# A change to a kernel

A Trainium2 kernel in raw Bass. Each change is traced through the code before it is run; then its result is given, and at the end why.

## The inputs

From the reference program:

~~~python
D_MODEL = 1024
BATCH = 1
SEQ = 256
DEPTH = 2
N_BRANCH = 4
MIX_W = D_MODEL // N_BRANCH
HEAD_DIM = 64
CONV_A_K = 31
NA_HEADS = MIX_W // HEAD_DIM
NA_ROWS = 8
NA_COLS = 16
GRID_W = 64
DIL_HEADS = MIX_W // HEAD_DIM
DIL_PAIRS = ((128, 1), (512, 4), (2048, 16))
SWA_Q_HEADS = MIX_W // HEAD_DIM
SWA_KV_HEADS = SWA_Q_HEADS // 2
SWA_WINDOW = 128
Q_BLOCK = 128
ROPE_THETA = 500000.0
ROPE_DIMS = HEAD_DIM // 4
D_FF = 2816
FFN_CONV_K = 3
EPS = 1e-6
NEG_INF = -1e30
IN_SIZES = (
    N_BRANCH * D_MODEL,
    2 * MIX_W,
    3 * NA_HEADS * HEAD_DIM,
    3 * DIL_HEADS * HEAD_DIM,
    SWA_Q_HEADS * HEAD_DIM,
    2 * SWA_KV_HEADS * HEAD_DIM,
)
N_IN = sum(IN_SIZES)
IN_SPLITS = [int(s) for s in np.cumsum(IN_SIZES)[:-1]]
DEPTH_2 = 1
CHUNK = 128
SSD_INNER = D_MODEL
SSD_HEADDIM = 64
SSD_HEADS = SSD_INNER // SSD_HEADDIM
SSD_GROUPS = 2
SSD_STATE = 128
SSD_CONV = 4
SSD_CONV_DIM = SSD_INNER + 2 * SSD_GROUPS * SSD_STATE
LRU_WIDTH = D_MODEL
LRU_BLOCKS = 4
def setup_inputs(seed=0):
    out = dict(first_inputs(seed))
    for name, value in second_inputs(seed + 1).items():
        if name != "x":
            out[name + "_2"] = value
    return out
def setup_inputs(seed=0):
    import zlib
    import numpy as np
    out = dict(_drawn_inputs(seed))
    spreads = {}
    factors = {'g_mix': 3.23,
     'gate_b': 8.0,
     'a_conv_b': 4.246,
     'a_ln_g': 3.628,
     'a_ln_b': 8.0,
     'na_qn': 8.0,
     'na_kn': 8.0,
     'na_rpb': 3.077,
     'dil_qn': 8.0,
     'dil_kn': 8.0,
     'swa_qn': 8.0,
     'swa_kn': 8.0,
     'swa_sink': 8.0,
     'ffn_conv_b': 4.457,
     'norm_mix_2': 3.556,
     'ssd_conv_b_2': 5.661,
     'ssd_norm_2': 29.068,
     'lru_conv_b_2': 8.386,
     'lru_b_a_2': 35.22,
     'lru_b_i_2': 50.322,
     'norm_ffn_2': 14.743,
     'ffn_conv_b_2': 21.062,
     'norm_final_2': 23.243,
     'ssd_d_2': 64.0}
    for name, (base, spread) in spreads.items():
        noise = np.random.default_rng([zlib.crc32(name.encode()), seed]).standard_normal(out[name].shape)
        drawn = base * np.exp(spread * noise) if base else spread * noise
        out[name] = __import__('jax').numpy.asarray(drawn.astype(out[name].dtype))
    for name, factor in factors.items():
        out[name] = (out[name] * factor).astype(out[name].dtype)
    return out
~~~

## The kernel

This version passes the check below. Parts that the changes do not touch are left out, as marked.

~~~python
from contextlib import ExitStack, contextmanager
import numpy as np
import concourse.bass as bass
from concourse import mybir
F32 = mybir.dt.float32
F32R = mybir.dt.float32r
ALU = mybir.AluOpType
ACT = mybir.ActivationFunctionType
AX = mybir.AxisListType.X
P = 128
T = 256
D = 1024
CH = D // P
DEPTH = 2
EPS = 1e-6
# ... lines 16 to 28 stand in the diff
UNITS1 = 4 + QKT + VT + 4 * CH + 2 * CH + 3 * FF1
UNITS_BEFORE = 4 + QKT + VT
PAD1 = -UNITS1 % RING
# ... lines 32 to 35 left out
BRANCH_ORDER = [*BRANCH_AT[:LAG + 1]] + [k for c in range(CH - LAG - 1) for k in (OUT_AT[c], BRANCH_AT[c + LAG + 1])] + [*OUT_AT[CH - LAG - 1:]]
PIECES = [
# ... lines 38 to 40 left out
def columns(widths):
    at, out = 0, {}
    for name, w in widths:
        out[name] = at
# ... lines 45 to 51 stand in the diff
FF2 = 3072 // P
RET_PARTS = [(), (), (0, 1), (2, 3), (4,), (5,), (6,), (7,)]
UNITS2 = CH + SSD_T + 1 + 4 + CH + CH + CH + CH + CH + 3 * 2 * CH + CH + 3 * FF2
W15 = T + T // 2
P2, NP2 = columns([("g_mix", CH), ("g_ffn", CH), ("g_out", CH), ("ssd_conv", 5 * SSD_T), ("dt_bias", 1), ("a_log", 1),
                   ("ssd_d", CH), ("ssd_g", CH), ("lru_conv", 5 * CH), ("b_a", CH), ("b_i", CH), ("lam", CH),
                   ("ffn", 4 * FF2)])
K2, NK2 = columns([("perm", P), ("cos", T), ("sin", T), ("causal", W15), ("decay", RET_H * W15),
# ... lines 60 to 67 stand in the diff
        self.eng, self.name, self.per_trip, self.found = eng, name, per_trip, found
        self.n, self.loops, self.n_loops, self.last = {}, [], 0, None
    def value(self, sem, role, back=0):
        v = self.n.get((sem.name, role), 0) - back
        for reg, loop in self.loops:
            per = self.per_trip.get((loop, sem.name, role), 0)
            if per:
                v = reg * per + v
        return v
    def skip(self, sem, k=1, role="wait"):
        self.n[(sem.name, role)] = self.n.get((sem.name, role), 0) + k * STEP.get(sem.name, 1)
    def next(self, sem, k=1, role="wait"):
        self.skip(sem, k, role)
        return self.value(sem, role)
    def inc(self, sem, k=1):
        self.skip(sem, k, "made")
        self.last = sem
        return k * STEP.get(sem.name, 1)
    def made(self, sem, back=0):
        return self.value(sem, "made", back)
# ... lines 88 to 91 left out
        before = dict(self.n)
# ... lines 93 to 100 left out
def program(nc, t, per_trip, found, blocks=3):
    with ExitStack() as ctx:
        def sb(name, n, dt=F32):
            return ctx.enter_context(nc.sbuf_tensor(name, [P, n], dt))
        def signal(name, step=1):
            sem = ctx.enter_context(nc.semaphore(name))
            STEP[sem.name] = step
            return sem
        raw = [sb(f"raw{s}", D) for s in range(RING)]
        w_hi = [sb(f"w_hi{s}", D, F32R) for s in range(RING)]
        w_lo = [sb(f"w_lo{s}", D, F32R) for s in range(RING)]
        both = sb("both", 2 * CH * T, F32R)
        h_hi, h_lo = (both, 0), (both, 1)
        y_hi, y_lo = sb("y_hi", 2 * CH * T, F32R), sb("y_lo", 2 * CH * T, F32R)
        f_hi, f_lo = sb("f_hi", 2 * T, F32R), sb("f_lo", 2 * T, F32R)
        zero = sb("zero", T, F32R)
        x = sb("x", 2 * D)
# ... lines 118 to 124 stand in the diff
        A2R, _ = columns([("v", 2 * D), ("y", CH * T), ("p", 2 * W15)])
        arena = sb("arena", max(NA1, NA2))
        rows, rstd = sb("rows", T), sb("rstd", T)
        small = sb("small", 64)
        pre = sb("pre", 4 * T)
        mixf = sb("mixf", 2 * T)
        prm = sb("prm", max(NP1, NP2))
        psum = ctx.enter_context(nc.psum_tensor("psum", [P, 8 * 512], F32))
        def a1(name, lo, n):
            return arena[:, A1[name] + lo:A1[name] + lo + n]
        def a2(name, lo, n, parts=P, table=A2):
            lo = lo + table[name]
            return arena[0:parts, lo:lo + n] if isinstance(lo, int) else arena[0:parts, bass.ds(lo, n)]
        def ar(name, lo, n, parts=P):
            return a2(name, lo, n, parts, A2R)
        def c2(name, lo, n, parts=P):
            return a2("consts", K2[name] + lo, n, parts)
        def p2(name, lo=0, n=1, parts=P):
            lo = lo + P2[name]
            return prm[0:parts, lo:lo + n] if isinstance(lo, int) else prm[0:parts, bass.ds(lo, n)]
        def seg(h):
# ... lines 146 to 151 stand in the diff
            return buf[:, half * D + lo:half * D + lo + n]
        def slot(s):
            return bank(4 + s, 0, T)
        def turned_chunk(c, lo=0, n=T):
# ... lines 156 to 163 left out
        ident, ones, ones256 = (common[:, K0[n]:K0[n] + P] for n in ("ident", "ones", "ones256"))
        def part_of(buf, c, lo, n):
            whole, part = buf
            return whole[:, (2 * c + part) * T + lo:(2 * c + part) * T + lo + n]
        def chunk(buf, c, n=1):
# ... lines 169 to 173 left out
        unit_done = signal("unit_done")
        slot_free = signal("slot_free")
        act_free = signal("act_free")
        x_in = [signal(f"x_in{q}", 16) for q in range(4)]
        loaded, consts1_full = signal("loaded", 16), signal("consts1_full", 16)
        params_full = signal("params_full", 16)
        bias_full = signal("bias_full", 16)
        init = signal("init")
        vec, act_own = signal("vec"), signal("act_own")
        gate_done = signal("gate_done")
        acc_done = signal("acc_done")
        x_ready, sq_ready, stat_ready = signal("x_ready"), signal("sq_ready"), signal("stat_ready")
        turned_in, diag_ready, part_ready, turned = (signal(n) for n in ("turned_in", "diag_ready", "part_ready", "turned"))
# ... lines 187 to 194 stand in the diff
        yhi_ready, ylo_ready = signal("yhi_ready"), signal("ylo_ready")
        mixf_ready = signal("mixf_ready")
        fhi_ready, flo_ready = signal("fhi_ready"), signal("flo_ready")
# ... lines 198 to 221 left out
        def _(sp):
# ... lines 223 to 227 left out
            for s in range(RING):
                sp.dma_start(raw[s][:, :], t["units"][s]).then_inc(raw_full[s], d.inc(raw_full[s]))
            def load(index, s):
                sp.wait_ge(hi_ready, d.next(hi_ready))
                sp.wait_ge(lo_ready, d.next(lo_ready))
                unit = t["units"][index] if isinstance(index, int) else t["units"][bass.ds(index, 1)].rearrange("a p c -> p (a c)")
# ... lines 234 to 281 left out
        def _(act):
            d = Desk(act, "act", per_trip, found)
            units_hi = [0]
            def high(n=1):
                for _ in range(n):
                    if not d.loops and d.n.get((hi_ready.name, "made"), 0) >= total_units:
                        return
                    s = units_hi[0] % RING
                    units_hi[0] += 1
                    act.wait_ge(raw_full[s], d.next(raw_full[s]))
                    act.wait_ge(unit_done, d.next(unit_done, 1, "slot"))
                    act.activation(w_hi[s][:, :], raw[s][:, :], ACT.Copy).then_inc(hi_ready, d.inc(hi_ready))
# ... lines 294 to 322 left out
            def copy_low(k):
                src, dst = low_part(k)
                act.activation(dst, src, ACT.Copy).then_inc(low_out, d.inc(low_out))
            def exps(p, h):
# ... lines 327 to 329 left out
                for r in range(2):
                    last = act.activation(bank(h, r * T, T), bank(h, r * T, T), ACT.Exp,
                                          bias=small[:, c + 2 + r:c + 3 + r], accum_out=small[:, c + 4 + r:c + 5 + r])
                if q_tile >= SWA_TILE:
                    head = q_tile - SWA_TILE + 2 * h
                    last = act.activation(small[:, c + 6:c + 8], small[:, c + 2:c + 4], ACT.Exp,
                                          bias=prm[:, P1["sink"] + head:P1["sink"] + head + 1])
                last.then_inc(exp_ready, d.inc(exp_ready))
            def turned_scores(h):
                act.wait_ge(pt_ready, d.next(pt_ready))
                act.activation(a1("pts", h * 512, 512), bank(2), ACT.Copy).then_inc(pts_ready, d.inc(pts_ready))
            def y_high(p):
                act.wait_ge(o_ready, d.next(o_ready))
                act.activation(chunk(y_hi, PIECES[p][4]), bank(3, T, T), ACT.Copy).then_inc(yhi_ready, d.inc(yhi_ready))
            d.skip(unit_done, RING)
            act.wait_ge(init, d.next(init))
            for layer in range(DEPTH):
                def load_params1():
                    act.dma_start(prm[:, :], t["params1"][layer])\
                        .then_inc(params_full, d.inc(params_full))
                    if layer == 0:
                        high()
# ... lines 352 to 361 stand in the diff
                for k in range(2):
# ... lines 363 to 396 stand in the diff
                    gate_tiles[0] += 1
# ... lines 398 to 406 stand in the diff
                    if p == LN_AT + 1:
                        act.wait_ge(hf_ready, d.next(hf_ready))
                        act.activation(a1("sg", 0, 2 * T), a1("conv", 0, 2 * T), ACT.Square).then_inc(sq_ready, d.inc(sq_ready))
                    if p == LN_AT + 2:
                        act.wait_ge(var_ready, d.next(var_ready))
                        act.activation(rows[:, :], bank(3, 0, T), ACT.Copy).then_inc(var_out, d.inc(var_out))
                    if not more:
                        act.activation(rows[:, :], rows[:, :], ACT.Sqrt, bias=small[:, 60:61]).then_inc(sd_ready, d.inc(sd_ready))
# ... lines 415 to 425 left out
                    else:
                        for k in range(2):
                            act.wait_ge(hf_ready, d.next(hf_ready))
                            act.activation(a1("sg", k * T, T), a1("conv", k * T, T), ACT.Silu,
                                           bias=prm[:, P1["ln_b"] + k:P1["ln_b"] + k + 1]).then_inc(act_own, d.inc(act_own))
                        act.wait_ge(d.last, d.made(d.last))
                        act.activation(chunk(y_hi, 0, 2), a1("sg", 0, 2 * T), ACT.Copy).then_inc(yhi_ready, d.inc(yhi_ready))
# ... lines 433 to 483 left out
            def next_slot():
                slots[0] += 1
                return (slots[0] - 1) % RING
# ... lines 487 to 692 left out
        def _(pe):
            d = Desk(pe, "pe", per_trip, found)
            n_units, n_slots = [0], [0]
            def next_slot():
                s = n_slots[0] % RING
                n_slots[0] += 1
                return s
            def mm3(out, hi, lo, r_hi, r_lo, start, stop, **kw):
                pe.matmul(out, hi, r_hi, start=start, stop=False, **kw)
                pe.matmul(out, lo, r_hi, start=False, stop=False, **kw)
                return pe.matmul(out, hi, r_lo, start=False, stop=stop, **kw)
            def blocks_of(w, k):
                return w[:, k * P:(k + 1) * P]
            def unit():
                s = n_units[0] % RING
                n_units[0] += 1
                pe.wait_ge(lo_ready, d.next(lo_ready))
                return s
            def linear_unit(src_hi, src_lo, first=None, free=slot_free):
                s = unit()
                o = slot(next_slot())
                if free is not None:
                    pe.wait_ge(free, d.next(free))
                for c in range(CH):
                    if first is not None:
                        pe.wait_ge(first, d.next(first))
                    last = mm3(o, blocks_of(w_hi[s], c), blocks_of(w_lo[s], c), chunk(src_hi, c), chunk(src_lo, c),
                               c == 0, c == CH - 1)
                last.then_inc(unit_done, d.inc(unit_done))
            def up_unit(first=None):
                s = unit()
                k = next_slot()
                pe.wait_ge(slot_free, d.next(slot_free))
# ... lines 726 to 732 left out
            def value_part(part):
                s = unit()
                if part == 0:
                    pe.wait_ge(slot_free, d.next(slot_free, 2))
                    pair[:] = [next_slot(), next_slot()]
                for half in range(2):
                    for c in range(CH // 2):
                        at = part * (CH // 2) + c, half * P, P
                        last = mm3(slot(pair[half]), part_of(h_hi, *at), part_of(h_lo, *at),
# ... lines 742 to 757 stand in the diff
                    last = mm3(bank(2 * half + g), hi[:, at:at + P], lo[:, at:at + P],
                               w_hi[s][:, g * 512:(g + 1) * 512], w_lo[s][:, g * 512:(g + 1) * 512],
# ... lines 760 to 782 left out
            def turn_norm():
                pe.wait_ge(slot_free, d.value(slot_free, "wait", -RING))
# ... lines 785 to 792 left out
            def scores(p):
                q_tile, k_tile = PIECES[p][:2]
                for h in range(2):
                    lo, hi = h * HD, (h + 1) * HD
                    for r in range(2):
                        at = A1["qk"] + q_tile * T + r * P
                        ak = A1["qk"] + k_tile * T
                        last = pe.matmul(bank(h, r * T, T), arena[lo:hi, at:at + P], arena[lo:hi, ak:ak + T],
                                         start=True, stop=True)
                    last.then_inc(s_ready, d.inc(s_ready))
# ... lines 803 to 844 left out
            for layer in range(DEPTH):
                turn_norm()
# ... lines 847 to 902 stand in the diff
                    turn_scores(p, 1)
                    if more:
                        scores(p + 1)
                    fill()
# ... lines 907 to 919 left out
                    if p in (LN_AT, LN_AT + 1):
                        pe.wait_ge(yhi_ready, d.value(yhi_ready, "wait", -1))
                        pe.wait_ge(ylo_ready, d.value(ylo_ready, "wait", -1))
# ... lines 923 to 1153 left out
        def _(dve):
# ... lines 1155 to 1224 left out
                        dve.tensor_scalar(small[:, c + 2:c + 4], small[:, c:c + 2], prm[:, P1["sink"] + head:P1["sink"] + head + 1], -1.0, ALU.max, ALU.mult)\
# ... lines 1226 to 1228 left out
            def weights(p, h):
# ... lines 1230 to 1235 left out
                dve.reciprocal(small[:, c + 4:c + 6], small[:, c + 4:c + 6]).then_inc(vec, d.inc(vec))
                dve.wait_ge(d.last, d.made(d.last))
                dve.tensor_tensor(a1("sc", (2 * (p % 2) + h) * 512, 512).rearrange("p (r k) -> p r k", r=2), bank(h).rearrange("p (r k) -> p r k", r=2),
                                  small[:, c + 4:c + 6].to_broadcast([P, 2, T]), ALU.mult).then_inc(sc_ready, d.inc(sc_ready))
# ... lines 1240 to 1245 left out
            dve.memset(a1("u", 0, 2 * (T + TAPS - 1)), 0.0).then_inc(vec, d.inc(vec))
            dve.memset(small[:, 60:61], EPS).then_inc(init, d.inc(init))
            dve.sem_inc(slot_free, RING)
# ... lines 1249 to 1258 left out
            for layer in range(DEPTH):
                norm(P1["g_mix"], new_params=True)
                for k in range(2):
                    dve.wait_ge(sg_ready, d.next(sg_ready))
                    lo = k * (T + TAPS - 1) + TAPS // 2
                    dve.tensor_tensor(a1("u", lo, T), slot(k), a1("sg", k * T, T), ALU.mult)\
                        .then_inc(slot_free if k else vec, d.inc(slot_free if k else vec, RING if k else 1))
                dve.wait_ge(slot_free, d.made(slot_free))
                d.skip(unit_done, RING + QKT + VT + 4 * CH)
                taps = iter(range(TAPS))
                def conv_taps(n):
                    for _ in range(n):
# ... lines 1271 to 1306 stand in the diff
                conv_taps(3)
                weights(0, 1)
                conv_taps(TAPS)
                for p in range(len(PIECES)):
                    if p + 1 < len(PIECES):
                        softmax_scores(p + 1)
                    else:
                        dve.wait_ge(sd_ready, d.next(sd_ready))
                        dve.reciprocal(rstd[:, :], rows[:, :]).then_inc(vec, d.inc(vec))
# ... lines 1316 to 1328 left out
                    if p == LN_AT:
                        dve.wait_ge(mean_ready, d.next(mean_ready))
# ... lines 1331 to 1337 stand in the diff
                    gat = a1("gates", c * 4 * T, 4 * T)
                    part = a1("sc", b * 512, 512)
                    dve.wait_ge(unit_done, d.next(unit_done))
                    dve.scalar_tensor_tensor(part, gat[:, 0:512], 1.0, one, ALU.add, ALU.mult).then_inc(vec, d.inc(vec))
                    dve.scalar_tensor_tensor(two, gat[:, 512:1024], 1.0, two, ALU.add, ALU.mult).then_inc(vec, d.inc(vec))
                    dve.wait_ge(d.last, d.made(d.last))
                    dve.tensor_tensor(part[:, T:2 * T], two[:, T:2 * T], part[:, T:2 * T], ALU.add).then_inc(vec, d.inc(vec))
                    dve.tensor_tensor(two[:, 0:T], two[:, 0:T], part[:, 0:T], ALU.add).then_inc(vec, d.inc(vec))
                    dve.wait_ge(d.last, d.made(d.last))
                    dve.tensor_tensor(two[:, 0:T], two[:, 0:T], part[:, T:2 * T], ALU.add).then_inc(mixf_ready, d.inc(mixf_ready))
# ... lines 1348 to 1351 left out
                    dve.sem_inc(slot_free, d.inc(slot_free, 2))
# ... lines 1353 to 1360 left out
                def ffn(j, b):
                    at = (lambda k, o: prm[:, bass.ds(j * 8 + (P1["ffn"] + 4 * k + o), 1)])
                    buf = [pre[:, (2 * b + k) * T:(2 * b + k + 1) * T] for k in range(2)]
# ... lines 1364 to 1392 left out
            def next_slot():
                slots[0] += 1
                return (slots[0] - 1) % RING
# ... lines 1396 to 1488 left out
                dve.tensor_copy(a2("qk", b * T, T), slot(s)).then_inc(slot_free, d.inc(slot_free))
# ... lines 1490 to 1497 left out
                dve.tensor_copy(a2("qk", (RING + q) * T, T), slot(s)).then_inc(slot_free, d.inc(slot_free))
# ... lines 1499 to 1565 left out
                dve.tensor_tensor(a2("qk", c * T, T), a2("qk", c * T, T), c2("cos", 0, T), ALU.mult)\
                    .then_inc(vec, d.inc(vec))
                dve.tensor_tensor(tmp, bank(1 + c % 3, 0, T), c2("sin", 0, T), ALU.mult)\
                    .then_inc(vec, d.inc(vec))
                dve.wait_ge(d.last, d.made(d.last))
                dve.tensor_tensor(a2("qk", c * T, T), a2("qk", c * T, T), tmp, ALU.add)\
# ... lines 1572 to 1636 left out
                shifted_taps(chunk(pre, b), s, "ffn", j, 4, 3, cg_ready)
# ... lines 1638 to 1659 left out
def constants():
    q = np.arange(T)
    common = np.zeros((P, NK0), np.float32)
    common[:, K0["ident"]:K0["ident"] + P] = np.eye(P)
    common[:, K0["ones"]:K0["ones"] + P] = 1.0 / D
# ... lines 1665 to 1686 stand in the diff
    swa = np.where(np.abs(diff) <= 128, 0.0, NEG)
    for name, m in (("dil", dil), ("swa", swa)):
        k1[:, K1[name]:K1[name] + 2 * T] = m.reshape(2, P, T).transpose(1, 0, 2).reshape(P, 2 * T)
    return common, k1
def cols(w, order):
    w = w[:, order]
    return w.reshape(CH, P, -1, P).transpose(2, 1, 0, 3).reshape(-1, P, D)
# ... lines 1694 to 1699 stand in the diff
    return v.reshape(-1, P).T
def interleave(*parts):
    return np.stack(parts, 1).reshape(-1, *parts[0].shape[1:])
# ... lines 1703 to 1709 left out
def block1_layout(a):
    units, params, bias = [], [], []
# ... lines 1712 to 1717 left out
    swa_heads = np.concatenate([np.arange(64) + 64 * h for h in (0, 2, 1, 3)])
    for l in range(DEPTH):
        w = a["w_in"][l]
# ... lines 1721 to 1729 stand in the diff
        wo = rows_of(a["w_out"][l])
        units.append(np.stack(lag2([(u,) for u in wb], wo)))
        up = cols(a["w_up"][l], np.arange(2 * 2816))
# ... lines 1733 to 1736 left out
        def put(name, m):
            p[:, P1[name]:P1[name] + m.shape[1]] = m
        put("g_mix", per_part(a["g_mix"][l]))
        put("g_ffn", per_part(a["g_ffn"][l]))
        put("gate_b", per_part(a["gate_b"][l].reshape(-1)[gate_order]))
        cw = a["a_conv_w"][l]
        put("conv_w", np.concatenate([cw[:, :P].T, cw[:, P:].T], 1))
# ... lines 1744 to 1751 stand in the diff
        put("ffn", ff.transpose(3, 2, 1, 0).reshape(P, FF1 * 8))
# ... lines 1753 to 1759 stand in the diff
    part, q = np.arange(P), np.arange(T)
    k[part ^ 1, K2["perm"] + part] = 1.0
    inv = np.float32(1.0) / (np.float32(10000.0) ** np.linspace(0.0, 1.0, 64, dtype=np.float32))
    ang = q.astype(np.float32)[None, :] * inv[part // 2][:, None]
# ... lines 1764 to 1774 left out
def block2_layout(a):
    w = a["w_in_2"][0]
    o = np.cumsum([0, 1024, 1536, 16, 1024, 1024, 512, 512, 1024, 1024, 3072])
    z, xbc, dt, ly, lx, qk, v, g, gates = (cols(w, np.arange(lo, hi)) for lo, hi in (
# ... lines 1779 to 1788 left out
    units = [lx, dt, xbc, interleave(lru, qk[:4]), qk[4:], ly, gb[1], v, z, g, gb[0], gb[2], wo, ff]
    p = np.zeros((P, NP2), np.float32)
    def put(name, m):
        p[:m.shape[0], P2[name]:P2[name] + m.shape[1]] = m
# ... lines 1793 to 1806 left out
    put("ffn", taps(a["ffn_conv_w_2"][0], a["ffn_conv_b_2"][0]))
# ... lines 1808 to 1812 left out
    units, params1, bias1 = block1_layout(a)
    units2, params2 = block2_layout(a)
    units += units2
    common, k1 = constants()
# ... lines 1817 to 1830 left out
~~~

## The check

Each version is built for the chip and then run in the instruction-level simulator with its race detector on. The run must end, and the outputs must be finite and agree with the reference within bounds. A version can fail by a data race, a semaphore race, a deadlock, NaN or inf, wrong values, a read of memory that it has not written, or a refusal by the build. The simulator fills memory that was never written with NaN and refuses most reads of bytes that still belong to an earlier tile.

## Change 1, to the kernel above

~~~diff
--- before.py
+++ after.py
@@ -16,13 +16,13 @@
 NEG = -1e30
 RING = 4
 HD = 64
+ROPE = 16
 NG1 = 4
 QKT = 11
 VT = 5
 TAPS = 31
 FF1 = 2816 // P
-TAPS_BESIDE = (2, 3, 3, 3, 1, 1, 1, 1, 1, 1, 1)
-K_TILES = ((2, 3), (6, 7), (10,))
+GROUP_TILES = (4, 4, 3)
 LAG = 3
 LN_AT = 2
 SCALE = 0.125
@@ -45,7 +45,7 @@
         at += w
     return out, at
 P1, NP1 = columns([("g_mix", CH), ("g_ffn", CH), ("gate_b", 4 * CH), ("conv_w", 2 * TAPS), ("conv_b", 2),
-                   ("ln_g", 2), ("ln_b", 2), ("qk_g", QKT), ("sink", 4), ("ffn", 8 * FF1)])
+                   ("ln_g", 2), ("ln_b", 2), ("sink", 4), ("ffn", 8 * FF1)])
 SSD_T = 12
 HEADS, GROUPS = 16, 2
 RET_H = 4
@@ -60,8 +60,7 @@
                    ("sel", HEADS * P), ("hot", 2 * RET_H * RET_H)])
 NSOFT = 2 * HEADS + CH
 K0, NK0 = columns([("ident", P), ("ones", P), ("ones256", P)])
-K1, NK1 = columns([("hstat", QKT * 2 * QKT), ("hsel", QKT * P), ("perm", P), ("cos", T), ("sin", T),
-                   ("dil", 2 * T), ("swa", 2 * T)])
+K1, NK1 = columns([("cos", 2 * ROPE), ("sin", 2 * ROPE), ("dil", 2 * T), ("swa", 2 * T)])
 STEP = {}
 class Desk:
     def __init__(self, eng, name, per_trip, found):
@@ -118,7 +117,7 @@
         common = sb("common", NK0)
         A1, NA1 = columns([("gates", 4 * CH * T), ("qk", QKT * T), ("v", 2 * VT * P), ("u", 2 * (T + TAPS - 1)),
                            ("conv", 2 * T), ("sg", 2 * T), ("sc", 4 * 2 * T), ("pts", 2 * 2 * T),
-                           ("consts", NK1), ("bias", 4 * 2 * T)])
+                           ("consts", NK1), ("bias", 4 * 2 * T), ("gain", 6 * HD)])
         A2, NA2 = columns([("xb", CH * T), ("r", CH * T), ("i", CH * T), ("qk", CH * T), ("xbc", SSD_T * T),
                            ("xdt", 2 * D), ("cb", GROUPS * W15), ("seg", 3 * W15), ("dt", 2 * T), ("tab", 4 * HEADS),
                            ("merged", CH * T), ("consts", NK2)])
@@ -146,6 +145,15 @@
             return a2("seg", h % 4 * W15, W15) if h % 4 < 3 else pre[:, 0:W15]
         def ck(name, lo, n, parts=P):
             return arena[0:parts, A1["consts"] + K1[name] + lo:A1["consts"] + K1[name] + lo + n]
+        def group_bank(g, half):
+            return bank(4 + 2 * (g % 2) + half)
+        def group_squares(g):
+            heads = 2 * GROUP_TILES[g]
+            return a1("gates", 16 * T, 1024).rearrange("p (r h d) -> p r h d", r=2, d=HD)[:, :, 0:heads]
+        def group_tokens(g, half, lo, n):
+            return a1("gates", 20 * T + g % 2 * 1024 + half * 512 + lo, n)
+        def head_factors(buf, g):
+            return buf[:, 0:4 * QKT].rearrange("p (r h) -> p r h", r=2)[:, :, 8 * g:8 * g + 2 * GROUP_TILES[g]]
         def bank(b, lo=0, n=512):
             return psum[:, b * 512 + lo:b * 512 + lo + n]
         def tok(buf, half, lo=0, n=D):
@@ -187,8 +195,9 @@
         low_out, sum_ready = signal("low_out"), signal("sum_ready")
         sd_ready, rest_ready, hf_ready = signal("sd_ready"), signal("rest_ready"), signal("hf_ready")
         hhi_ready, hlo_ready = signal("hhi_ready"), signal("hlo_ready")
-        sg_ready, qc_ready, qr_ready = signal("sg_ready"), signal("qc_ready"), signal("qr_ready")
-        bc_ready, qn_ready, pm_ready, rope_ready = (signal(n) for n in ("bc_ready", "qn_ready", "pm_ready", "rope_ready"))
+        sg_ready, gain_ready = signal("sg_ready"), signal("gain_ready")
+        qsq_ready, qsum_ready, qsd_ready, kn_ready, qt_ready, qk_ready = (
+            signal(n) for n in ("qsq_ready", "qsum_ready", "qsd_ready", "kn_ready", "qt_ready", "qk_ready"))
         conv_ready, mean_ready, var_ready, var_out = (signal(n) for n in ("conv_ready", "mean_ready", "var_ready", "var_out"))
         s_ready, negm_ready, exp_ready, sc_ready = (signal(n) for n in ("s_ready", "negm_ready", "exp_ready", "sc_ready"))
         pt_ready, pts_ready, o_ready = (signal(n) for n in ("pt_ready", "pts_ready", "o_ready"))
@@ -352,10 +361,8 @@
                 norm(load_params1, P1["g_mix"], 2 if layer else 3, True)
                 act.activation(prm[:, P1["gate_b"]:P1["gate_b"] + 4 * CH], prm[:, P1["gate_b"]:P1["gate_b"] + 4 * CH], ACT.Copy, scale=0.5)\
                     .then_inc(act_own, d.inc(act_own))
-                q_gains = prm[:, P1["qk_g"]:P1["qk_g"] + 12].rearrange("p (a b) -> p a b", b=4)[:, :, 0:2]
-                act.activation(q_gains, q_gains, ACT.Copy, scale=SCALE).then_inc(act_own, d.inc(act_own))
                 act.wait_ge(d.last, d.made(d.last))
-                act.dma_start(a1("bias", 0, 4 * 2 * T), t["bias1"][layer])\
+                act.dma_start(a1("bias", 0, 4 * 2 * T + 6 * HD), t["bias1"][layer])\
                     .then_inc(bias_full, d.inc(bias_full))
                 high()
                 d.skip(unit_done, 2)
@@ -363,34 +370,48 @@
                     high()
                     act.wait_ge(unit_done, d.next(unit_done))
                     act.activation(a1("sg", k * T, T), slot(2 + k), ACT.Sigmoid).then_inc(sg_ready, d.inc(sg_ready))
-                for k in range(QKT):
+                q_gains = a1("gain", 0, 6 * HD).rearrange("p (a b d) -> p a b d", a=3, b=2)[:, :, 0]
+                act.wait_ge(bias_full, d.next(bias_full))
+                act.activation(q_gains, q_gains, ACT.Copy, scale=SCALE).then_inc(gain_ready, d.inc(gain_ready))
+                act.activation(small[:, 57:58], small[:, 60:61], ACT.Sqrt)
+                def squares(g):
+                    act.wait_ge(unit_done, d.next(unit_done, 4))
+                    for half in range(2):
+                        act.activation(a1("gates", 16 * T + half * 512, GROUP_TILES[g] * P), group_bank(g, half)[:, 0:GROUP_TILES[g] * P], ACT.Square)\
+                            .then_inc(qsq_ready, d.inc(qsq_ready))
+                def roots(g):
+                    act.wait_ge(qsum_ready, d.next(qsum_ready))
+                    act.activation(head_factors(rows, g), head_factors(rows, g), ACT.Sqrt, scale=1.0 / HD, bias=small[:, 60:61])\
+                        .then_inc(qsd_ready, d.inc(qsd_ready))
+                def queries(g):
+                    act.wait_ge(kn_ready, d.next(kn_ready))
+                    for half in range(2):
+                        last = act.activation(group_tokens(g, half, 0, 2 * P), group_bank(g, half)[:, 0:2 * P], ACT.Copy)
+                        if GROUP_TILES[g] < 4:
+                            last = act.activation(a1("v", (half * VT + VT - 1) * P, P), group_bank(g, half)[:, 3 * P:4 * P], ACT.Copy)
+                    last.then_inc(act_free, d.inc(act_free, 2))
+                def turned_tiles(b, j, n):
+                    act.wait_ge(qt_ready, d.next(qt_ready))
+                    act.activation(a1("qk", j * T, n * T), bank(b, 0, n * T), ACT.Copy).then_inc(qk_ready, d.inc(qk_ready))
+                high(4)
+                for g in range(3):
+                    squares(g)
+                    high(2)
+                    roots(g)
+                    if g:
+                        turned_tiles(0, 4 * g - 4, 2)
+                        turned_tiles(1, 4 * g - 2, 2)
                     high()
-                    act.wait_ge(unit_done, d.next(unit_done))
-                    act.activation(a1("gates", (8 + k) * T, T), slot(k % RING), ACT.Square)
-                    act.activation(a1("qk", k * T, T), slot(k % RING), ACT.Copy, scale=prm[:, P1["qk_g"] + k:P1["qk_g"] + k + 1])\
-                        .then_inc(qc_ready, d.inc(qc_ready))
-                def values(j):
-                    act.wait_ge(unit_done, d.next(unit_done, 2))
-                    for half in range(2):
-                        act.activation(a1("v", (half * VT + 2 * j) * P, 2 * P), slot((QKT + 2 * j + half) % RING), ACT.Copy)\
-                            .then_inc(act_free, d.inc(act_free))
-                high()
-                act.activation(small[:, 57:58], small[:, 60:61], ACT.Sqrt)
-                high()
-                act.wait_ge(stat_ready, d.next(stat_ready))
-                act.activation(rows[:, 0:4 * QKT], bank(0, 0, 4 * QKT), ACT.Sqrt, bias=small[:, 60:61])\
-                    .then_inc(sd_ready, d.inc(sd_ready))
+                    queries(g)
+                    high()
                 act.activation(small[:, 62:63], small[:, 60:61], ACT.Exp)
-                values(0)
-                high()
-                high()
-                values(1)
+                act.wait_ge(unit_done, d.next(unit_done, 4))
+                for half in range(2):
+                    last = act.activation(a1("v", half * VT * P, 4 * P), group_bank(3, half), ACT.Copy)
+                last.then_inc(act_free, d.inc(act_free, 2))
                 high()
                 exps(0, 0)
-                act.wait_ge(unit_done, d.next(unit_done))
-                v = a1("v", 0, 2 * VT * P).rearrange("p (h c) -> p h c", h=2)[:, :, (VT - 1) * P:VT * P]
-                act.activation(v, slot((QKT + VT - 1) % RING).rearrange("p (h c) -> p h c", h=2), ACT.Copy)\
-                    .then_inc(act_free, d.inc(act_free))
+                turned_tiles(2, 8, 2)
                 gate_tiles = [0]
                 def gate():
                     g = gate_tiles[0]
@@ -398,9 +419,9 @@
                     act.wait_ge(unit_done, d.next(unit_done))
                     act.activation(a1("gates", g * T, T), slot((UNITS_BEFORE + g) % RING), ACT.Tanh, scale=0.5,
                                    bias=prm[:, P1["gate_b"] + g:P1["gate_b"] + g + 1]).then_inc(act_free, d.inc(act_free))
-                high()
+                gate()
                 exps(0, 1)
-                gate()
+                turned_tiles(2, 10, 1)
                 for p in range(len(PIECES)):
                     more = p + 1 < len(PIECES)
                     high()
@@ -742,16 +763,6 @@
                                    w_hi[s][:, c * T:(c + 1) * T], w_lo[s][:, c * T:(c + 1) * T],
                                    part == 0 and c == 0, part == 1 and c == CH // 2 - 1)
                 last.then_inc(unit_done, d.inc(unit_done))
-            def value_unit():
-                s = unit()
-                o = slot(next_slot())
-                pe.wait_ge(act_free, d.next(act_free))
-                for half in range(2):
-                    for c in range(CH):
-                        at = c, half * P, P
-                        last = mm3(o[:, half * P:(half + 1) * P], part_of(h_hi, *at), part_of(h_lo, *at),
-                                   blocks_of(w_hi[s], c), blocks_of(w_lo[s], c), c == 0, c == CH - 1)
-                last.then_inc(unit_done, d.inc(unit_done))
             def token_rows(s, hi, lo, c, half, final=False, first=False):
                 at = c * T + half * P
                 for g in range(2):
@@ -847,56 +858,47 @@
                 linear_unit(h_hi, h_lo, hlo_ready)
                 for _ in range(3):
                     linear_unit(h_hi, h_lo)
-                def statistic(j):
-                    pe.wait_ge(qc_ready, d.next(qc_ready))
+                def group_unit(g, part):
+                    s = unit()
+                    if part == 0:
+                        free = slot_free if g < 2 else act_free
+                        pe.wait_ge(free, d.next(free, 2))
+                        next_slot(), next_slot()
                     for half in range(2):
-                        last = pe.matmul(bank(0, half * 2 * QKT + 2 * j, 2), a1("gates", (8 + j) * T + half * P, P),
-                                         ck("hstat", j * 2 * QKT + 2 * j, 2), start=True, stop=True)
-                    return last
-                def partner(j):
-                    pe.matmul(bank(1 + j % 2, 0, T), ck("perm", 0, P), a1("qk", j * T, T), start=True, stop=True)\
-                        .then_inc(pm_ready, d.inc(pm_ready))
-                def beside_tile(j):
-                    last = statistic(j)
-                    if j >= 6:
-                        pe.wait_ge(rope_ready, d.next(rope_ready))
-                    if j >= 4:
-                        partner(j)
-                    return last
-                def spread():
-                    for n, tiles in enumerate(K_TILES):
-                        for k, j in enumerate(tiles):
-                            for half in range(2):
-                                for h in range(2):
-                                    at = half * 2 * QKT + 2 * j + h
-                                    last = pe.matmul(bank(n, k * T + half * P, P)[h * HD:(h + 1) * HD, :], rstd[:, at:at + 1].to_broadcast([P, HD]),
-                                                     ident, start=True, stop=True)
-                        last.then_inc(bc_ready, d.inc(bc_ready))
-                for j in range(QKT):
-                    linear_unit(h_hi, h_lo, free=None if 4 <= j < 8 else slot_free)
-                    if j == 0:
-                        pe.wait_ge(consts1_full, 16)
-                    else:
-                        beside_tile(j - 1)
-                value_part(0)
-                statistic(QKT - 1).then_inc(stat_ready, d.inc(stat_ready))
-                pe.wait_ge(rope_ready, d.next(rope_ready))
-                partner(QKT - 1)
-                value_part(1)
-                pe.wait_ge(qr_ready, d.next(qr_ready))
-                pe.wait_ge(rope_ready, d.next(rope_ready, 2))
-                spread()
-                value_part(0)
-                value_part(1)
-                pe.wait_ge(qn_ready, d.next(qn_ready, 5))
-                scores(0)
-                value_unit()
+                        for c in range(2):
+                            at = 2 * part + c, half * P, P
+                            cols = slice(c * 512, (c + 1) * 512)
+                            last = mm3(group_bank(g, half), part_of(h_hi, *at), part_of(h_lo, *at), w_hi[s][:, cols], w_lo[s][:, cols],
+                                       part == 0 and c == 0, part == 3 and c == 1)
+                    last.then_inc(unit_done, d.inc(unit_done))
+                def turn_tiles(g, tiles, b):
+                    for k, j in enumerate(tiles):
+                        for half in range(2):
+                            last = pe.transpose(bank(b, k * T + half * P, P), group_tokens(g, half, j * P, P), ident)
+                    last.then_inc(qt_ready, d.inc(qt_ready))
                 def fill():
                     linear_unit(h_hi, h_lo, free=act_free)
+                for g in range(4):
+                    for part in range(4):
+                        group_unit(g, part)
+                        if g >= 2 and part == 0:
+                            if g == 3:
+                                pe.wait_ge(qk_ready, d.next(qk_ready, 2))
+                            turn_tiles(g - 2, (0, 1), 0)
+                            turn_tiles(g - 2, (2, 3), 1)
+                        if g == 3 and part == 2:
+                            pe.wait_ge(qk_ready, d.next(qk_ready, 2))
+                            scores(0)
+                pe.wait_ge(act_free, d.value(act_free, "wait", -1))
+                turn_tiles(2, (0, 1), 2)
                 fill()
+                pe.wait_ge(qk_ready, d.next(qk_ready))
+                turn_tiles(2, (2,), 2)
                 for p in range(len(PIECES)):
                     more = p + 1 < len(PIECES)
                     fill()
+                    if p == 0:
+                        pe.wait_ge(qk_ready, d.next(qk_ready))
                     turn_scores(p, 0)
                     fill()
                     pe.wait_ge(pts_ready, d.next(pts_ready))
@@ -1271,36 +1273,54 @@
                         i = next(taps, None)
                         if i is not None:
                             tap(i)
-                def rope_start(j):
-                    dve.scalar_tensor_tensor(a1("pts", j % 2 * T, T), slot(j % RING), prm[:, P1["qk_g"] + j:P1["qk_g"] + j + 1], ck("cos", 0, T), ALU.mult, ALU.mult)\
-                        .then_inc(slot_free, d.inc(slot_free))
-                def rope_end(j):
-                    o = bank(1 + j % 2, 0, T)
-                    dve.wait_ge(pm_ready, d.next(pm_ready))
-                    dve.tensor_tensor(o, o, ck("sin", 0, T), ALU.mult).then_inc(vec, d.inc(vec))
-                    dve.wait_ge(d.last, d.made(d.last))
-                    dve.tensor_tensor(a1("qk", j * T, T), o, a1("pts", j % 2 * T, T), ALU.add).then_inc(rope_ready, d.inc(rope_ready))
+                def gained(g):
+                    n_keys = 2 * GROUP_TILES[g] - 4
+                    gains = a1("gain", 2 * g * HD, 2 * HD).rearrange("p (a d) -> p a d", a=2)
+                    for half in range(2):
+                        b = group_bank(g, half)
+                        dve.wait_ge(qsq_ready, d.next(qsq_ready))
+                        for k, heads in enumerate((4, n_keys)):
+                            part = b[:, k * 2 * P:k * 2 * P + heads * HD].rearrange("p (h d) -> p h d", d=HD)
+                            dve.tensor_tensor(part, part, gains[:, k].unsqueeze(1).broadcast_to([P, heads, HD]), ALU.mult).then_inc(vec, d.inc(vec))
+                    dve.reduce_sum(head_factors(rows, g), group_squares(g), AX).then_inc(qsum_ready, d.inc(qsum_ready))
+                def rope(g):
+                    heads = 2 * GROUP_TILES[g]
+                    whole = [group_bank(g, half)[:, 0:heads * HD].rearrange("p (h d) -> p h d", d=HD)[:, :, 0:ROPE] for half in range(2)]
+                    other = [a1("pts", half * 8 * ROPE, heads * ROPE).rearrange("p (h d) -> p h d", d=ROPE) for half in range(2)]
+                    def angle(name, half, lo=0, n=ROPE):
+                        return ck(name, half * ROPE + lo, n).unsqueeze(1).broadcast_to([P, heads, n])
+                    n = ROPE // 2
+                    dve.wait_ge(vec, d.made(vec))
+                    for half in range(2):
+                        for lo in (0, n):
+                            dve.tensor_tensor(other[half][:, :, lo:lo + n], whole[half][:, :, n - lo:2 * n - lo], angle("sin", half, lo, n), ALU.mult)\
+                                .then_inc(vec, d.inc(vec))
+                    for half in range(2):
+                        dve.wait_ge(vec, d.made(vec, 2 - half))
+                        dve.tensor_tensor(whole[half], whole[half], angle("cos", half), ALU.mult).then_inc(vec, d.inc(vec))
+                    for half in range(2):
+                        dve.wait_ge(vec, d.made(vec, 1))
+                        dve.tensor_tensor(whole[half], whole[half], other[half], ALU.add).then_inc(vec, d.inc(vec))
+                def keys(g):
+                    n_keys = 2 * GROUP_TILES[g] - 4
+                    dve.wait_ge(vec, d.made(vec))
+                    for half in range(2):
+                        part = group_bank(g, half)[:, 2 * P:2 * P + n_keys * HD].rearrange("p (h d) -> p h d", d=HD)
+                        out = group_tokens(g, half, 2 * P, n_keys * HD).rearrange("p (h d) -> p h d", d=HD)
+                        last = dve.tensor_tensor(out, part, head_factors(rstd, g)[:, half, 4:].to_broadcast([P, n_keys, HD]), ALU.mult)
+                    last.then_inc(kn_ready, d.inc(kn_ready))
+                conv_taps(10)
+                dve.wait_ge(gain_ready, d.next(gain_ready))
                 dve.wait_ge(consts1_full, 16)
-                for j in range(QKT):
-                    if j >= 5:
-                        rope_end(j - 1)
-                    if j >= 4:
-                        dve.wait_ge(qc_ready, d.next(qc_ready, 1 if j > 4 else 5))
-                        rope_start(j)
-                    conv_taps(TAPS_BESIDE[j])
-                rope_end(QKT - 1)
-                dve.wait_ge(sd_ready, d.next(sd_ready))
-                dve.reciprocal(rstd[:, 0:4 * QKT], rows[:, 0:4 * QKT]).then_inc(qr_ready, d.inc(qr_ready))
-                conv_taps(2)
-                dve.wait_ge(rope_ready, d.made(rope_ready))
-                for n, tiles in enumerate(K_TILES):
-                    dve.wait_ge(bc_ready, d.next(bc_ready))
-                    for k, j in enumerate(tiles):
-                        dve.tensor_tensor(a1("qk", j * T, T), a1("qk", j * T, T), bank(n, k * T, T), ALU.mult)\
-                            .then_inc(qn_ready, d.inc(qn_ready))
-                    if n == 2:
-                        conv_taps(2)
-                dve.wait_ge(bias_full, d.next(bias_full))
+                for g in range(3):
+                    gained(g)
+                    conv_taps(2)
+                    dve.wait_ge(qsd_ready, d.next(qsd_ready))
+                    dve.reciprocal(head_factors(rstd, g), head_factors(rows, g)).then_inc(vec, d.inc(vec))
+                    if g:
+                        rope(g)
+                    keys(g)
+                    conv_taps(3)
                 softmax_scores(0)
                 conv_taps(1)
                 weights(0, 0)
@@ -1331,7 +1351,7 @@
                         for k in range(2):
                             dve.tensor_tensor(a1("conv", k * T, T), a1("conv", k * T, T), bank(3, 0, T), ALU.subtract)\
                                 .then_inc(hf_ready if k else vec, d.inc(hf_ready if k else vec))
-                dve.wait_ge(act_free, d.next(act_free, VT + 4 * CH))
+                dve.wait_ge(act_free, d.next(act_free, 8 + 4 * CH))
                 def mix(c):
                     b = c % 2
                     one, two = bank(4 + 2 * b), bank(5 + 2 * b)
@@ -1665,22 +1685,10 @@
     common[:, K0["ones256"]:K0["ones256"] + P] = 1.0 / 256
     k1 = np.zeros((P, NK1), np.float32)
     part = np.arange(P)
-    for j in range(QKT):
-        for h in range(2):
-            k1[h * HD:(h + 1) * HD, K1["hstat"] + j * 2 * QKT + 2 * j + h] = 1.0 / HD
-            k1[2 * j + h, K1["hsel"] + j * P + h * HD:K1["hsel"] + j * P + (h + 1) * HD] = 1.0
-    dim = part % HD
-    partner = np.where(dim < 8, part + 8, np.where(dim < 16, part - 8, part))
-    k1[partner, K1["perm"] + part] = 1.0
-    inv = 500000.0 ** (-np.arange(0, 16, 2) / 16.0)
-    ang = np.float32(q)[None, :] * np.float32(inv)[:, None]
-    cos, sin = np.ones((P, T)), np.zeros((P, T))
-    for p in range(P):
-        if dim[p] < 16:
-            cos[p] = np.cos(ang[dim[p] % 8])
-            sin[p] = np.sin(ang[dim[p] % 8]) * (-1 if dim[p] < 8 else 1)
-    k1[:, K1["cos"]:K1["cos"] + T] = cos
-    k1[:, K1["sin"]:K1["sin"] + T] = sin
+    inv = 500000.0 ** (-np.arange(0, ROPE, 2) / ROPE)
+    ang = np.float32(q)[:, None] * np.float32(inv)[None, :]
+    for name, m in (("cos", np.concatenate([np.cos(ang)] * 2, 1)), ("sin", np.concatenate([-np.sin(ang), np.sin(ang)], 1))):
+        k1[:, K1[name]:K1[name] + 2 * ROPE] = m.reshape(2, P, ROPE).transpose(1, 0, 2).reshape(P, 2 * ROPE)
     diff = q[:, None] - q[None, :]
     count = sum(((diff % dil == 0) & (np.abs(diff) <= w // 2)).astype(int) for w, dil in ((128, 1), (512, 4), (2048, 16)))
     dil = np.where(count > 0, np.log(np.maximum(count, 1)), NEG)
@@ -1694,6 +1702,9 @@
 def cols_by_two(w, order):
     w = w[:, order]
     return w.reshape(2, CH // 2, P, -1, 2 * P).transpose(3, 0, 2, 1, 4).reshape(-1, P, D)
+def cols_by_four(w, order):
+    w = w[:, order]
+    return w.reshape(4, CH // 4, P, -1, 4 * P).transpose(3, 0, 2, 1, 4).reshape(-1, P, D)
 def rows_of(w):
     return w.reshape(-1, P, D)
 def per_part(v):
@@ -1721,9 +1732,9 @@
         o = np.cumsum([0, 4096, 512, 768, 768, 256, 256])
         gate_order = np.arange(4096).reshape(4, CH, P).transpose(1, 0, 2).ravel()
         na, dil, sq, kv = o[2], o[3], o[4], o[5]
-        qk = np.concatenate([na + np.arange(512), dil + np.arange(512), sq + swa_heads, kv + np.arange(128)])
-        v = np.concatenate([na + 512 + np.arange(256), dil + 512 + np.arange(256), kv + 128 + np.arange(128)])
-        units += [cols(w, o[1] + np.arange(512)), cols(w, qk), cols_by_two(w, v[:-P]), cols(w, v[-P:]), cols(w, gate_order)]
+        qkv = np.concatenate([na + np.arange(512), dil + np.arange(512), sq + swa_heads, kv + np.arange(256),
+                              na + 512 + np.arange(256), dil + 512 + np.arange(256)])
+        units += [cols(w, o[1] + np.arange(512)), cols_by_four(w, qkv), cols(w, gate_order)]
         wb = a["w_branch"][l].copy().reshape(4, 256, D)
         wb[3] = wb[3][swa_heads]
         wb = wb.reshape(4 * 2, P, CH, P).transpose(2, 1, 0, 3).reshape(CH, P, D)
@@ -1744,8 +1755,7 @@
         put("conv_b", per_part(a["a_conv_b"][l]))
         put("ln_g", per_part(a["a_ln_g"][l]))
         put("ln_b", per_part(a["a_ln_b"][l]))
-        gains = ["na_qn"] * 2 + ["na_kn"] * 2 + ["dil_qn"] * 2 + ["dil_kn"] * 2 + ["swa_qn"] * 2 + ["swa_kn"]
-        put("qk_g", np.stack([np.tile(a[g][l], 2) for g in gains], 1))
+        gains = np.concatenate([a[g][l] for g in ("na_qn", "na_kn", "dil_qn", "dil_kn", "swa_qn", "swa_kn")])
         put("sink", np.broadcast_to(a["swa_sink"][l], (P, 4)))
         fw, fb = a["ffn_conv_w"][l].reshape(3, 2, FF1, P), a["ffn_conv_b"][l].reshape(2, FF1, P)
         ff = np.concatenate([fw, fb[None]], 0)
@@ -1753,7 +1763,7 @@
         params.append(p)
         b = a["na_rpb"][l][:, dr[:, :, None, None], delta[None, None, :, :]]
         b = np.where(inside[None, None, None], b, np.float32(NEG)).transpose(0, 1, 3, 2, 4).reshape(4, 2, P, T)
-        bias.append(b.transpose(2, 0, 1, 3).reshape(P, 4 * 2 * T))
+        bias.append(np.concatenate([b.transpose(2, 0, 1, 3).reshape(P, 4 * 2 * T), np.broadcast_to(gains, (P, 6 * HD))], 1))
     return units, np.stack(params), np.stack(bias)
 def constants2():
     k = np.zeros((P, NK2), np.float32)
~~~

### Trace

1. Hunks in order.
 - Constants: `ROPE = 16` and `GROUP_TILES = (4, 4, 3)` replace `TAPS_BESIDE` and `K_TILES`.
 - `P1` loses `qk_g`. `K1` shrinks to token-major cos/sin plus the masks. `A1` gains `gain` after `bias`.
 - New helpers: `group_bank` (banks 4-7), `group_squares` and `group_tokens` (in `gates`), `head_factors` (rows/rstd).
 - Semaphores: six go, seven come.
 - ACT: bias DMA widened; new `squares`, `roots`, `queries`, `turned_tiles`; `high` calls moved.
 - PE: `value_unit`, `statistic`, `partner`, `spread` go; `group_unit`, `turn_tiles` come.
 - DVE: `gained`, `rope`, `keys` replace the old rope; the act_free wait becomes `8 + 4 * CH`.
 - Host: `cols_by_four`, new constants, gains appended to the bias.

2. Do the weights match the product? `cols_by_four` gives unit (n, part) as [P, 2 chunks, 512]. `group_unit` takes chunk `2 * part + c` and columns `c*512:(c+1)*512`. Each half has its own bank, with start at part 0, c 0 and stop at part 3, c 1. Sixteen units equal QKT + VT. Output is 128 tokens by 512 fp32, one bank, which is legal. Column order: group 0 is na q,k; group 1 dil q,k; group 2 swa q, k, v; group 3 na v, dil v. `kv + np.arange(256)` puts v at `3 * P`, copied to tile VT-1. Group 3 goes to v tiles 0-3. All agree with the old order.

3. slot_free. The initial 4 go to the four linear units. DVE adds RING after the gated product; groups 0 and 1 wait for 6 and 8. Supply and use in this stretch were 11 and 11, now 4 and 4.

4. act_free. Queries give 2, 4, 6, values give 8. PE takes 2 and 4 for groups 2 and 3, then fills wait for 5, 6, 7, 8, 9. The wait for 5 means 6 has arrived, so banks 4,5 are free; 7 means 8, banks 6,7; 9 is gate 0, slot 0. Slots before the fills are 4 + 8 = 12, so fill 0 uses slot 0, matching `UNITS_BEFORE` = 20. The surplus after the last fill was 37 - 33 = 4, now 40 - 36 = 4; DVE waits for 40. Line 903 onward is partly hidden, but the surplus it must cover is unchanged.

5. Could the moved `high` calls block? ACT's `d.skip(unit_done, RING)` implies an offset of 4, so high m needs unit m-4 done. Taking four by the end of the norm (its body is hidden), then 5, 6, 7 follow. `high(4)` reaches 11, needing unit 7. Group 0 is units 5-8. `high(2)` reaches 13, needing unit 9 of group 1, which is free on slot_free. Then 14, 15. Group 1 iteration: 17 needs unit 13, whose wait for act_free 2 was met by `queries(0)`. Group 2 iteration: 21 needs unit 17, whose wait for 4 was met by `queries(1)`. 22 and 23 follow, then 24 before `exps(0, 0)`. The old count at the piece loop was also 24. The order closes without a cycle.

6. qt_ready and qk_ready. PE turns group 0 after unit 13 (qt 1, 2); ACT copies in trip g=1 (qk 1, 2). PE waits for qk 2 before turning group 1 into banks 0,1 (qt 3, 4); ACT copies in trip g=2 (qk 4). PE waits for qk 4 after unit 19, then `scores(0)` writes banks 0,1. Tiles 8,9 go to bank 2 (qt 5). Fill 0 runs unit 21, wanted by `gate()`. PE waits for qk 5, turns tile 10 (qt 6), and waits for 6 before `turn_scores`. ACT copies tiles 8,9 before `gate()` and tile 10 after `exps(0, 1)`. PE's extra fill needs act_free 6, already 8. No circle. `PIECES` is hidden, so piece 0 using only tiles 0-7 cannot be confirmed; the old placing of the bias wait right before `softmax_scores(0)` suggests a neighbourhood piece.

7. Are token tiles written before the transpose? Queries are written by ACT before act_free; keys by DVE before kn_ready, which ACT waits on first. PE waits for act_free 2, 4, and 5 through `d.value(act_free, "wait", -1)`. Reuse of `group_tokens(0)` by group 2: `keys(2)` follows `squares(2)`, which needs unit 16, after PE's transposes at unit 13. Per the Trainium skill's TensorE page, matmuls complete in program order. Squares are overwritten only after `roots` waited for qsum_ready. Gates 16 and up are written only after many later fills.

8. Could two engines touch one bank? `gained` half 0 waits for the first qsq_ready while ACT squares half 1 in the next bank. After kn_ready DVE leaves the pair and ACT reads it; PE writes only after act_free. The PSUM page's collision rule concerns the same bank and quadrant; each hand-over here has a semaphore.

9. DVE hazards in `rope`. Let vec be M on entry, all complete. Four products give M+4. Half 0 cos waits for M+2, both of its reads; half 1 waits for M+5-1 = M+4. The adds wait for M+5 and M+6, each covering its own cos product. `keys` waits for M+8. For g=0 the wait covers gains and the reciprocal. The VectorE page warns that back-to-back reads are stale without a semaphore; none of these reads lacks one. Each instruction has one PSUM tensor input, and PSUM outputs are fp32.

10. Values. `lo=0` takes dims 8:16 times -sin, `lo=8` takes 0:8 times +sin, as before. Group 0 skips rope, as tiles below 4 did. Gain precedes rope; the squares precede the gain. `scale=1.0 / HD` replaces the hstat weight. Heads sit at `half*22 + 8g + h`, equal to the old `half*22 + 2j + h`, so the queries' factor in the softmax finds its place. Gains are ordered q, k per group; only q is scaled by SCALE.

11. Moved waits. bias_full is now waited on by ACT, and DVE inherits it through gain_ready before both gains and bias. PE's consts1_full wait goes with its reads; DVE keeps one before the sines. The stat_ready and sd_ready increments go together with their waits. `bias` and `gain` are adjacent, 2048 + 384 columns, matching the host array; the DRAM declaration is hidden. `A1` totals 20476 columns, less than before.

12. Taps: 10 + 15 + 1 + 3 = 29, the rest by `conv_taps(TAPS)`. The body of `tap` is hidden; a wait on the last increment would still cover the previous tap on the in-order queue.

13. Weighing: no fault in the printed lines. The riskiest new access is `scores(0)` into banks 0 and 1 just read by ACT, closed by `pe.wait_ge(qk_ready, d.next(qk_ready, 2))` reaching 4. What remains is the hidden `PIECES`, the tap body, and acceptance of the `unsqueeze`/`broadcast_to` patterns. The forecast is a pass.

Verdict before the run: it passes the check (chance of passing: 82 in 100).

### Result

The version passed the check.

## Why change 1 passed

A near version deadlocked:

~~~text
DeadlockException: Deadlock detected!
simulate(): machine quiescent with 19 timeline(s) still parked — deadlock:
  core 0 I-11990: parked on SemWait { wait: SyncWait { sync_type: semaphore, id: 148, ant_name: Some("s_ready"), wait_mode: sem_ge_imm, wait_value: Some(3), wait_reg: None }, receive_overhead_ns: 7 }
  core 0 I-141: parked on SemWait { wait: SyncWait { sync_type: semaphore, id: 104, ant_name: Some("hi_ready"), wait_mode: sem_ge_imm, wait_value: Some(27), wait_reg: None }, receive_overhead_ns: 0 }
[cut]
~~~

From that version to this one:

~~~diff
--- before.py
+++ after.py
@@ -895,5 +895,4 @@
                 pe.wait_ge(qk_ready, d.next(qk_ready))
                 turn_tiles(2, (2,), 2)
-                for p in range(len(PIECES)):                fill()
                 for p in range(len(PIECES)):
                     more = p + 1 < len(PIECES)
~~~

The fill count on PE is the delicate place. Each `fill()` takes one unit and one `act_free`. ACT frees a slot only after it has read that slot's bank, and between gates it waits for PE's score work. The printed order has one `fill()` before `turn_tiles(2, (2,), 2)`, and the piece loop then opens with its own `fill()` and reaches `turn_scores(p, 0)` and `scores(p + 1)`. That order holds the balance: uses 4 + 32 against supplies 8 + 32.

The near version differs in one line, `for p in range(len(PIECES)):                fill()`. That is a complete loop which runs a fill for every piece before any piece starts. `scores(0)` has made `s_ready` 2, so the parked wait for 3 is the wait for `scores(1)`, which PE never reached. The parked wait for `hi_ready` 27 shows the unit stream stopped too: ACT has converted 24 units before the piece loop and adds more only as it goes on.

PE is likely parked in one of the extra fills, on `act_free` or `lo_ready`; the message does not name it. The rule comes from the code's counts and the message: PE's queue may not ask for slots that ACT frees only after later PE work.

On a chip. No chip run of this version is shown, and a pass in the simulator leaves that open.

The trace in hindsight. The forecast was right. Steps 4 to 6 decided it: act_free 2, 4, then 5 to 9 for the fills, 40 supplied against 36 used, 24 conversions before the piece loop, and `qk_ready` 2, 4, 5, 6 all recount correctly. So do the `vec` waits of step 9, the 20476 columns of step 11 and the 29 taps of step 12. Step 4 rested on 32 fills of which some lines are hidden, step 5 on the hidden norm, step 6 on the hidden `PIECES`, step 12 on the hidden body of `tap`, and step 11 left the DRAM declaration open. The pass settles these for the simulator, together with the build's acceptance of the `unsqueeze` and `broadcast_to` patterns.

To carry over. When a change reorders filler units among a matmul queue's score work, count the fills issued before each hand-over and check that every slot they claim is freed by work that does not itself wait for a later instruction on that queue.
